# A change to a kernel

A Trainium2 kernel in Tile for eight cores. Each change is traced through the code before it is run; then its result is given, and at the end why.

## The inputs

From the reference program:

~~~python
D_MODEL = 1024
BATCH = 1
SEQ = 256
DEPTH = 2
HEAD_DIM = 64
H_A = 4
H_B = 4
H_C = 8
D_MIX = (H_A + H_B + H_C) * HEAD_DIM
IDX_HEADS = 8
IDX_DIM = 64
TOPK_MAX = 256
DILATIONS = ((128, 1), (512, 4), (2048, 16))
Q_BLOCK = 128
D_FF = 2816
N_MOD = 9
IN_COLS = 3 * D_MIX + IDX_HEADS * IDX_DIM + IDX_DIM + IDX_HEADS
EPS = 1e-6
kernel_name = 'hybrid_dsa_stickbreak_dilated_macaron_adaln'
_drawn_inputs = setup_float32
def setup_float32(seed: int = 0) -> dict:
    key = jax.random.key(0)
    ks = jax.random.split(key, 24)
    f32 = jnp.float32
    L, D = DEPTH, D_MODEL
    def nrm(k, shape, scale):
        return jax.random.normal(k, shape, f32) * scale
    def gain(k, shape):
        return 1.0 + 0.05 * jax.random.normal(k, shape, f32)
    return {
        'x': nrm(ks[0], (BATCH, SEQ, D), 1.0),
        'c': nrm(ks[1], (BATCH, D), 1.0),
        'w_ada': nrm(ks[2], (L, D, N_MOD * D), 0.5 * D ** -0.5),
        'b_ada': nrm(ks[3], (L, N_MOD * D), 0.02),
        'norm_ffn1': gain(ks[4], (L, D)),
        'w_gate1': nrm(ks[5], (L, D, D_FF), D ** -0.5),
        'w_up1': nrm(ks[6], (L, D, D_FF), D ** -0.5),
        'w_down1': nrm(ks[7], (L, D_FF, D), D_FF ** -0.5),
        'norm_mix': gain(ks[8], (L, D)),
        'w_in': nrm(ks[9], (L, D, IN_COLS), D ** -0.5),
        'qn_a': gain(ks[10], (L, HEAD_DIM)),
        'kn_a': gain(ks[11], (L, HEAD_DIM)),
        'qn_c': gain(ks[12], (L, HEAD_DIM)),
        'kn_c': gain(ks[13], (L, HEAD_DIM)),
        'g_out': gain(ks[14], (L, D_MIX)),
        'w_out': nrm(ks[15], (L, D_MIX, D), D_MIX ** -0.5),
        'norm_ffn2': gain(ks[16], (L, D)),
        'w_gate2': nrm(ks[17], (L, D, D_FF), D ** -0.5),
        'w_up2': nrm(ks[18], (L, D, D_FF), D ** -0.5),
        'w_down2': nrm(ks[19], (L, D_FF, D), D_FF ** -0.5),
    }
def setup_float32(seed=0):
    import zlib
    import numpy as np
    out = dict(_drawn_inputs(seed))
    spreads = {}
    factors = {'norm_ffn1': 3.479,
     'qn_a': 6.543,
     'kn_a': 7.548,
     'qn_c': 5.5,
     'kn_c': 6.939,
     'norm_ffn2': 4.286}
    for name, (base, spread) in spreads.items():
        noise = np.random.default_rng([zlib.crc32(name.encode()), seed]).standard_normal(out[name].shape)
        drawn = base * np.exp(spread * noise) if base else spread * noise
        out[name] = jnp.asarray(drawn.astype(out[name].dtype))
    for name, factor in factors.items():
        out[name] = (out[name] * factor).astype(out[name].dtype)
    return out
def setup_inputs():
    return {k: jnp.asarray(v).astype(jnp.bfloat16) for k, v in setup_float32(0).items()}
~~~

## The kernel

This version passes the check below. Parts that the changes do not touch are left out, as marked.

~~~python
import contextlib
import numpy as np
import concourse.bass as bass
from concourse import mybir
BF = mybir.dt.bfloat16
H16 = mybir.dt.float16
F32 = mybir.dt.float32
I32 = mybir.dt.int32
ALU = mybir.AluOpType
ACT = mybir.ActivationFunctionType
AX = mybir.AxisListType
GROUPS = [list(range(8))]
# ... lines 13 to 15 left out
EPS = 1e-6
# ... lines 17 to 33 left out
def _consts():
    slopes = np.exp2(-8.0 * np.arange(1, 13, dtype=np.float32) / 12).astype(np.float32)
    i = np.arange(12)
    sa, sc = slopes[i % 3 == 2], slopes[i % 3 != 2]
    T = np.arange(256)
    dist = (T[:, None] - T[None, :])
    causal = dist >= 0
# ... lines 41 to 49 stand in the diff
    def split(b):
        b = np.maximum(b, -60000.0)
        hi = b.astype(np.float16)
        return np.stack([hi, (b - hi.astype(np.float32)).astype(np.float16)], axis=-2)
    ba = np.zeros((8, 128, 256), np.float32)
    bc = np.zeros((8, 128, 384), np.float32)
    cnt = (dist <= 128) * 1 + (dist % 4 == 0) * 1 + (dist % 16 == 0) * 1
    cnt = np.where(causal, cnt, 0)
    lc = np.where(cnt > 0, np.log(np.maximum(cnt, 1)), NEG).astype(np.float32)
    for r in range(8):
        h = r % 2
        full = np.where(causal, -sa[r // 2] * dist, NEG).astype(np.float32)
        ba[r] = full[h * 128:(h + 1) * 128]
        full = np.where(cnt > 0, -sc[r] * dist, 0).astype(np.float32) + lc
        bc[r, :, 0:128] = full[0:128, 0:128]
        bc[r, :, 128:384] = full[128:256]
# ... lines 66 to 78 left out
def _body(tc, ins, out):
    nc = tc.nc
    cn = {k: nc.inline_tensor(v, name="c_" + k) for k, v in _consts().items()}
    with contextlib.ExitStack() as es:
        pool = es.enter_context(tc.sbuf_pool(name="sb", bufs=1))
        rot = es.enter_context(tc.sbuf_pool(name="rot", bufs=1))
        ps = es.enter_context(tc.psum_pool(name="ps", bufs=1))
        def mm_tile(shape, dt=F32, name="mm"):
            return ps.tile(shape, dt, name=name, tag="mm", bufs=6)
        def sm_tile(shape, dt=F32, name="sm"):
            return ps.tile(shape, dt, name=name, tag="sm", bufs=2)
        def tmp(shape, dt, name, bufs=1):
            return rot.tile(shape, dt, name=name, tag=name, bufs=bufs)
        def mm(*a, **k):
            return nc.tensor.matmul(*a, **k)
# ... lines 94 to 96 left out
        def start(dst, src, after=None):
# ... lines 98 to 115 left out
        def load_const(name, shape, src, dt):
            t = pool.tile(shape, dt, name=name)
            dma(t[:], src)
            return t
# ... lines 120 to 126 left out
        def table(fn):
            nc.scalar.activation(scr2[:], scr[:], fn)
# ... lines 129 to 134 left out
        ident16 = pool.tile([128, 128], H16, name="ident16")
        identb = pool.tile([128, 128], BF, name="identb")
        identf = pool.tile([128, 128], F32, name="identf")
# ... lines 138 to 165 left out
        def load_in(l, part):
            w = ins["w_in"][l]
            ti, th = win[l]
# ... lines 169 to 172 left out
            else:
                dma(ti[:, :, 576:648], w[:, 1280:1352].rearrange("(j p) f -> p j f", p=128))
                dma(ti[:, :, 512:576], w[:, bass.ds(hd * 64 + 1608, 64)].rearrange("(j p) f -> p j f", p=128))
                for dst, off, idx in ((0, 0, hd), (64, 2120, pid), (128, 256, hd), (192, 2632, pid),
                                      (256, 512, hd), (320, 1864, hd), (384, 3144, pid), (448, 1352, hd)):
                    dma(th[:, :, dst:dst + 64], w[:, bass.ds(idx * 64 + off, 64)].rearrange("(j p) f -> p j f", p=128))
        def load_out(l):
            t = pool.tile([128, 12, 128], BF, name=f"wo{l}")
# ... lines 181 to 184 left out
        gu, wd, win, wo = {}, {}, {}, {}
        gu[0, 1] = load_gu(0, 1)
        issue(3)
        pid = nc.partition_id()
        hf = pid % 2
        hd = pid // 2
        wd[0, 1] = load_down(0, 1)
        load_ada(0, 2, 5)
# ... lines 193 to 199 stand in the diff
        nc.vector.memset(phalf[:], -0.5)
# ... lines 201 to 206 stand in the diff
            t = mm_tile([128, 512], name="warm")
            for i in range(n):
                mm(t[:], lhsT=ident16[:], rhs=wz[:], start=True, stop=True)
        def exchange(dst, src, stream, **kw):
            with tc.collective(replica_groups=GROUPS, shared_outs=[dst], sems=1, stream=stream) as cc:
                (recv,) = cc.sems
                inc = cc.remote_dma_broadcast_einops(dst, src, remote_sem=recv, **kw)
                cc.wait_inc(recv, inc, acquire=[dst])
        def gather(dst, src, stream):
            exchange(dst, src, stream, repeat="R p f -> S p R f")
        def a2a(dst, src, stream):
            exchange(dst, src, stream, rearrange="R p S f -> S p R f")
        md = {l: pool.tile([128, 9], F32, name=f"md{l}") for l in range(2)}
        gain = {l: pool.tile([128, 3], F32, name=f"gain{l}") for l in range(2)}
        gates = {l: pool.tile([128, 3], F32, name=f"gate{l}") for l in range(2)}
# ... lines 222 to 228 stand in the diff
            mods_mm.append(x)
            ms_ = pool.tile([128, 8, nm], F32, name="ms" + name)
            nc.scalar.copy(ms_[:], p[:].rearrange("p m b -> p b m"))
            mr = pool.tile([128, 8, nm], F32, name="mr" + name)
            a2a(mr[:], ms_[:], "M")
            return mr
        def mods_recv(l, mr, nm, name, spans):
            red = pool.tile([128, nm], F32, name="red" + name)
            first = nc.vector.tensor_reduce(out=red[:], in_=mr[:].rearrange("p r m -> p m r"), axis=AX.X, op=ALU.add)
# ... lines 238 to 242 left out
        def gain_cols(l, s0, s1):
            nc.vector.scalar_tensor_tensor(out=gain[l][:, s0:s1], in0=md[l][:, 3 * s0 + 1:3 * s1 - 1:3], scalar=1.0,
                                           in1=colt[:, 18 + 2 * s0 + l:17 + 2 * s1 + l:2], op0=ALU.add, op1=ALU.mult)
# ... lines 246 to 267 left out
        def x_first(l, s, h):
            pay = col_pay()
            sq = tmp([128, 128], BF, "sq", 2)
            nc.scalar.activation(sq[:], xT[h][:], ACT.Square)
            nc.vector.tensor_scalar(out=pay[:, 0:128], in0=xT[h][:], scalar1=gain[l][:, s:s + 1], scalar2=None, op0=ALU.mult)
            nc.vector.tensor_copy(pay[:, 128:130], md[l][:, 3 * s:3 * s + 1].to_broadcast([128, 2]))
            return pay, sq
        def x_send(ctx, h, rcv):
            pay, sq = ctx
            st = sm_tile([128, 1], name="st")
            mm(st[:], lhsT=sq[:], rhs=cst[:], start=True, stop=True)
            x = nc.vector.tensor_scalar(out=pay[:, 130:132].bitcast(F32), in0=st[:], scalar1=EPS / 8, scalar2=None, op0=ALU.add)
            gather(rcv[:, h].bitcast(I32), pay[:].bitcast(I32), "AB"[h])
            return x
        sh = {}
        def shift_cols(l):
            p = pool.tile([128, 2], H16, name=f"shp{l}")
            nc.vector.tensor_copy(p[:], md[l][:, 3:4].to_broadcast([128, 2]))
            sh[l] = pool.tile([128, 8, 2], H16, name=f"sh{l}")
            gather(sh[l][:].bitcast(I32), p[:].bitcast(I32), "M")
        def new_rcv(l, s):
# ... lines 289 to 295 stand in the diff
            rb = [None, None]
            def r_first(h):
                ms = tmp([128, 1], F32, "msf", 2)
                nc.vector.tensor_reduce(out=ms[:], in_=rcv[:, h, :, 130:132].bitcast(F32).rearrange("p k c -> p c k"), axis=AX.X, op=ALU.add)
                rc = tmp([128, 1], F32, "rcf", 2)
                nc.gpsimd.tensor_tensor(out=rc[:], in0=ms[:], in1=phalf[:, 0:1], op=ALU.pow)
                return rc
            pend = []
            def block(h, b, rc=None, mid=None):
                o, n = MB[b]
                p = mm_tile([128, 2, 129], name="pgu")
                first = None
                for q, w in enumerate((wg, wu)):
# ... lines 309 to 313 left out
                if rc is not None:
                    rp = sm_tile([128, 128], name="rp")
# ... lines 316 to 318 left out
                bc = tmp([128, 2], F32, "bcol", 3)
# ... lines 320 to 331 left out
            def flush():
                if pend:
                    pend.pop()()
# ... lines 335 to 348 left out
            def finish(h, rs):
# ... lines 350 to 360 left out
                nl, ns, nr = nxt
                box = []
                def a():
                    acc = mm_tile([128, 128], name="acc")
                    for k in range(8):
                        mm(acc[:], lhsT=ident16[:], rhs=rs[:, k, :], start=(k == 0), stop=(k == 7))
                    residual(acc[:], l, s, h)
                    box.append(x_first(nl, ns, h))
                def b():
                    return x_send(box[0], h, nr)
                return a, b
            rc = r_first(0)
            issue(loads[0], block(0, 0, rc))
            prev[0]()
            block(0, 1, None, lambda: issue(loads[1], prev[1]()))
            block(0, 2)
# ... lines 377 to 384 stand in the diff
            block(1, 0, rc)
            block(1, 1)
            if post:
# ... lines 388 to 473 stand in the diff
            ki2 = tmp([128, 256], H16, "ki2")
# ... lines 475 to 560 stand in the diff
            def wdiag(hh, eng):
# ... lines 562 to 572 stand in the diff
                for g in range(2):
                    for q in range(2):
                        ksrc = (ki2 if q == 0 else KK)[64 * q:64 * q + 64, :]
# ... lines 576 to 597 stand in the diff
                    m8 = tmp([128, 8], F32, "m8", 2)
                    nc.vector.max(out=m8[:], in_=wk[:])
                    yield m8
                    if it < 7:
                        nwk = tmp([128, 256], F32, "wk", 2)
                        nc.vector.match_replace(out=nwk[:], in_to_replace=m8[:], in_values=wk[:], imm_value=-3.0e38)
                        wk = nwk
                        yield None
            tk = topk()
            def step(n):
                r = None
# ... lines 609 to 650 stand in the diff
            sto = tmp([128, 4], F32, "sto")
            pbt = mm_tile([128, 2, 128], H16, name="pbt")
            for b in range(2):
                nc.tensor.transpose(pbt[:, b, :], ab[:, b * 128:(b + 1) * 128], ident16[:])
            ptb = tmp([128, 2, 128], H16, "ptb")
            nc.scalar.copy(ptb[:], pbt[:])
            pob = mm_tile([128, 192], name="pob")
            for b in range(2):
                mm(pob[64:128, 0:128], lhsT=V[:, b, 64:128], rhs=ptb[:, b, :], start=(b == 0), stop=(b == 1))
            pobq = sm_tile([128, 64], name="pobq")
            for b in range(2):
# ... lines 662 to 692 stand in the diff
            mm(poc[:, 0:128], lhsT=V[:, 0, 128:192], rhs=ptc[:, 0, :], start=True, stop=True)
            for b in range(2):
                mm(poc[:, 128:256], lhsT=V[:, b, 128:192], rhs=ptc[:, 1 + b, :], start=(b == 0), stop=(b == 1))
            pocq = sm_tile([128, 2, 64], name="pocq")
# ... lines 697 to 712 stand in the diff
            rlb = sm_tile([128, 64], name="rlb")
            for t in range(2):
# ... lines 715 to 727 stand in the diff
            for b in range(2):
                mm(poaq[:], lhsT=pta[b][:], rhs=V[:, b, 0:64], start=(b == 0), stop=(b == 1))
            poa = mm_tile([128, 64], name="poa")
            for t in range(2):
                for b in range(2):
                    mm(poa[64 * t:64 * t + 64, :], lhsT=V[:, b, 0:64], rhs=pta[b][:, 64 * t:64 * t + 64], start=(b == 0), stop=(b == 1))
            pay2 = tmp([128, 68], H16, "pay2")
            nc.scalar.activation(sqo[:], poaq[:], ACT.Square, scale=rls[:, 3:4], accum_out=sto[:, 3:4])
            nc.vector.scalar_tensor_tensor(out=pay2[:, 0:64], in0=poa[:], scalar=gcol[:, 2 + l:3 + l], in1=rlbs[:], op0=ALU.mult, op1=ALU.mult)
            nc.vector.scalar_tensor_tensor(out=pay2[:, 64:68].bitcast(F32), in0=sto[:, 3:4].to_broadcast([128, 2]), scalar=EPS / 4,
                                           in1=hmask[:], op0=ALU.add, op1=ALU.mult)
            od = pool.tile([128, 8, 68], H16, name=f"od{l}", tag="od")
# ... lines 740 to 749 stand in the diff
            pyc = [mm_tile([128, 128], name="pyc") for _ in range(2)]
            pyb = [mm_tile([128, 128], name="pyb") for _ in range(2)]
            pya = [mm_tile([128, 128], name="pya") for _ in range(2)]
            nc.vector.tensor_reduce(out=so[:, 0:4], in_=oc[:, :, 256:264].bitcast(F32).rearrange("p k c -> p c k"), axis=AX.X, op=ALU.add)
            rsqrt(ro[:, 0:4], so[:, 0:4], 4)
            def heads_cb(h):
                for k in range(8):
                    mm(pyc[h][:], lhsT=oc[0:64, k, hs[h]], rhs=wo[l][0:64, k, :], start=(k == 0), stop=(k == 7))
                    if k % 2 == 0:
                        mm(pyb[h][:], lhsT=oc[64:128, k + h, 0:128], rhs=wo[l][64:128, 4 + k // 2, :], start=(k == 0), stop=(k == 6))
            def heads_a(h):
                for kk in range(4):
                    for t in range(2):
                        w = wo[l][0:64, 8 + kk, :] if t == 0 else wo[l][64:128, kk, :]
                        x = mm(pya[h][64 * t:64 * t + 64, :], lhsT=od[64 * t:64 * t + 64, 2 * kk + h, 0:64], rhs=w, start=(kk == 0), stop=(kk == 3))
                return x
            def scale_cb(h):
                nc.scalar.mul(y3[h][:, 0, :], pyc[h][:], ro[:, h:h + 1])
                nc.vector.tensor_scalar(out=y3[h][:, 1, :], in0=pyb[h][:], scalar1=ro[:, 2 + h:3 + h], scalar2=None, op0=ALU.mult)
            pyt = [None, None]
            def join(h, gs):
                for g in gs:
# ... lines 772 to 786 stand in the diff
            join(1, (2,))
            residual(pyt[0][:], l, 1, 0)
            c0 = x_first(nxt[0], nxt[1], 0)
            residual(pyt[1][:], l, 1, 1)
            x_send(c0, 0, nxt[2])
            c1 = x_first(nxt[0], nxt[1], 1)
            table(ACT.Silu)
            issue(loads2, x_send(c1, 1, nxt[2]))
            warm(2)
        mods_recv(0, mra, 2, "a", ((0, 2),))
        gain_cols(0, 0, 1)
        rcv = new_rcv(0, 0)
        for h in range(2):
            nc.vector.tensor_scalar(out=pay0[h][:, 0:128], in0=xT[h][:], scalar1=gain[0][:, 0:1], scalar2=None, op0=ALU.mult)
            x = nc.vector.tensor_copy(pay0[h][:, 128:130], md[0][:, 0:1].to_broadcast([128, 2]))
            x = x_send((pay0[h], sq0[h]), h, rcv)
# ... lines 803 to 806 left out
        gcol = pool.tile([128, 4], F32, name="gcol")
        gam = pool.tile([128, 2], F32, name="gam")
        for dst, off, idx in ((0, 512, pid), (64, 256, hd)):
            nc.scalar.dma_start(out=rows[32:34, dst:dst + 64], in_=ins["g_out"][:, bass.ds(idx * 64 + off, 64)])
        for dst in (0, 64):
# ... lines 812 to 815 left out
        def hook0():
# ... lines 817 to 819 left out
            def post():
# ... lines 821 to 828 left out
            return post
        def hook0b():
            mrd = mods_send(0, [5, 6, 7, 8], "d")
            def post():
# ... lines 833 to 835 left out
            return post
        mrc = []
        def hook1a():
            mrc.append(mods_send(1, list(range(9)), "c"))
        def hook1():
            mods_recv(1, mrc[0], 9, "c", ((0, 9),))
            shift_cols(1)
            gain_cols(1, 0, 3)
            gate_cols(1, 0, 3)
# ... lines 845 to 853 stand in the diff
                maskb = load_const("maskb", [128, 256], cn["maskb"][bass.ds(hf, 1)].rearrange("o p f -> (o p) f"), H16)
                biasc = load_const("biasc", [128, 2, 384], cn["biasc"][bass.ds(pid, 1)].rearrange("o p s f -> (o p) s f"), H16)
                biasa = load_const("biasa", [128, 2, 256], cn["biasa"][bass.ds(pid, 1)].rearrange("o p s f -> (o p) s f"), H16)
                load_ada(0, 5, 7)
                load_ada(0, 7, 9)
                ada[1] = pool.tile([128, 9216], BF, name="ada1")
# ... lines 860 to 864 left out
                n1 = len(todo)
                gu[1, 1] = load_gu(1, 1)
                wd[1, 1] = load_down(1, 1)
                win[1] = alloc_in(1)
                load_in(1, 1)
                load_in(1, 0)
                wo[1] = load_out(1)
            else:
                gu[1, 2] = load_gu(1, 2)
# ... lines 874 to 880 stand in the diff
            else:
                end = ffn(1, 2, 2, rcv2, None, nop)
                end[0]()
~~~

## The check

Each version is built for the chip and then run in the instruction-level simulator with its race detector on. The run must end, and the outputs must be finite and agree with the reference within bounds. A version can fail by a data race, a semaphore race, a deadlock, NaN or inf, wrong values, a read of memory that it has not written, or a refusal by the build. The simulator fills memory that was never written with NaN and refuses most reads of bytes that still belong to an earlier tile. Tile gives a tile its slot at its first write; tiles of one tag take their slots in the order in which the code first writes them, while other ready work may be reordered; a deadlock over slots is found when the kernel is built.

## Change 1, to the kernel above

~~~diff
--- before.py
+++ after.py
@@ -41,9 +41,9 @@
     c = {}
     c["identf"] = np.eye(128, dtype=np.float32)
     c["ident16"] = np.eye(128, dtype=np.float16)
-    blk = np.zeros((128, 2), np.float32)
-    blk[:64, 0] = 1
-    blk[64:, 1] = 1
+    blk = np.zeros((128, 128), np.float16)
+    blk[:64, :64] = 1 / 64
+    blk[64:, 64:] = 1 / 64
     c["blk"] = blk
     im = np.where(causal, -T[None, :] * 1e-25, NEG).astype(np.float32)
     c["idxmask"] = im.reshape(2, 128, 256)
@@ -193,7 +193,7 @@
         win[0] = alloc_in(0)
         load_in(0, 1)
         load_in(0, 0)
-        blk = load_const("blk", [128, 2], cn["blk"][:, :], F32)
+        blk = load_const("blk", [128, 128], cn["blk"][:, :], H16)
         cst = pool.tile([128, 1], BF, name="cst")
         nc.vector.memset(cst[:], 1.0 / 1024)
         phalf = pool.tile([128, 8], F32, name="phalf")
@@ -201,6 +201,8 @@
         gsc = pool.tile([128, 3], F32, name="gsc")
         nc.vector.memset(gsc[:], 0.5)
         nc.vector.memset(gsc[:, 1:2], 1.0)
+        cmean = pool.tile([128, 128], BF, name="cmean")
+        nc.vector.memset(cmean[:], 1.0 / 128)
         wz = pool.tile([128, 512], H16, name="wz")
         nc.vector.memset(wz[:], 0.0)
         def warm(n):
@@ -222,7 +224,7 @@
         mods_mm = []
         def mods_send(l, ms, name):
             nm = len(ms)
-            p = sm_tile([128, nm, 8], name="pm" + name)
+            p = (mm_tile if l else sm_tile)([128, nm, 8], name="pm" + name)
             for i, m in enumerate(ms):
                 for b in range(8):
                     x = mm(p[:, i, b:b + 1], lhsT=ada[l][:, m * 1024 + b * 128:m * 1024 + b * 128 + 128], rhs=cond[:], start=True, stop=True)
@@ -289,7 +291,7 @@
             return pool.tile([128, 2, 8, PW], H16, name=f"rcv{l}{s}", tag=f"rcv{s}")
         def residual(p, l, s, h):
             nc.vector.scalar_tensor_tensor(out=xT[h][:], in0=p, scalar=gates[l][:, s:s + 1], in1=xT[h][:], op0=ALU.mult, op1=ALU.add)
-        def ffn(l, i, s, rcv, nxt, prev, loads=(0, 0, 0, 0), hook=None, pre=None):
+        def ffn(l, i, s, rcv, nxt, prev, loads=(0, 0, 0, 0), hook=None):
             wg, wu = gu[l, i]
             d = wd[l, i]
             hid = [tmp([128, 3, 128], H16, "hid", 2) for _ in range(2)]
@@ -377,8 +379,6 @@
             if nxt is None:
                 dgate = tmp([128, 128], H16, "dgate")
                 nc.vector.tensor_scalar(out=dgate[:], in0=ident16[:], scalar1=gates[l][:, s:s + 1], scalar2=None, op0=ALU.mult)
-            if pre:
-                pre[0]()
             fA = finish(0, down(0))
             rc = r_first(1)
             post = hook() if hook else None
@@ -388,86 +388,59 @@
                 post()
             fA[0]()
             block(1, 2, None, fA[1])
-            if pre:
-                pre[1]()
+            flush()
+            if i == 1:
+                nc.scalar.preload_act_table_set("natural_log_exp_and_others")
             return finish(1, down(1))
-        def bias_cols(l, blocks, name):
-            nb = len(blocks)
-            pb = mm_tile([128, nb], name="pb")
-            for i, (w, o, n) in enumerate(blocks):
-                for j in range(8):
-                    mm(pb[0:n, i:i + 1], lhsT=w[:, j, o:o + n], rhs=sh[l][:, j, 0:1],
-                       start=(j == 0 and i == 0), stop=(j == 7), skip_group_check=True)
-            bc = tmp([128, nb], F32, "bc" + name)
-            for i, (w, o, n) in enumerate(blocks):
-                if i == 0 or n < 128:
-                    k = sum(x[2] == n for x in blocks)
-                    nc.scalar.copy(bc[0:n, i:i + k], pb[0:n, i:i + k])
-            bd = tmp([128, nb, 128], H16, "bd" + name)
-            for i, (w, o, n) in enumerate(blocks):
-                nc.vector.tensor_scalar(out=bd[0:n, i, :], in0=ident16[0:n, :], scalar1=bc[0:n, i:i + 1], scalar2=None, op0=ALU.mult)
-            return bd
-        def bias_row(l, parts):
-            br = tmp([1, 200], H16, "brow")
-            p = mm_tile([1, 200], name="pbr")
-            d0 = 0
-            for i, (w, o, n) in enumerate(parts):
-                for j in range(8):
-                    mm(p[:, d0:d0 + n], lhsT=sh[l][:, j, 0:1], rhs=w[:, j, o:o + n],
-                       start=(j == 0 and i == 0), stop=(j == 7), skip_group_check=True)
-                d0 += n
-            nc.scalar.copy(br[:, 0:d0], p[:, 0:d0])
-            return br
-        def bias_kq(l, box):
-            ti, th = win[l]
-            box.append(bias_cols(l, ((th, 0, 128), (th, 128, 128), (ti, 512, 128), (th, 448, 64)), "k"))
-        def bias_v(l, box):
-            ti, th = win[l]
-            box.append(bias_row(l, ((th, 256, 192), (ti, 640, 8))))
-        def bias_i(l, box):
-            ti, th = win[l]
-            box.append(bias_cols(l, [(ti, b * 128, 128) for b in range(4)], "i"))
+        def diag(dst, n, col):
+            nc.vector.tensor_scalar(out=dst, in0=ident16[0:n, 0:n], scalar1=col, scalar2=None, op0=ALU.mult)
         def rsqrt(dst, src, n):
             t = tmp([128, n], F32, "ln", 2)
             nc.scalar.activation(t[:], src, ACT.Ln)
             nc.scalar.activation(dst, t[:], ACT.Exp, scale=-0.5)
-        def mix(l, rm, nxt, prev, bias, loads, loads2, hook, hook2):
+        def mix(l, rm, nxt, prev, loads, loads2, hook, hook2):
             ti, th = win[l]
-            ms, rc, rinv, e2, pkk = ([None, None] for _ in range(5))
+            rm_st = rm[:, :, :, 130:132].bitcast(F32)
+            ms, rc = [None, None], [None, None]
             rib = tmp([128, 256], H16, "rib")
             rbq = tmp([128, 256], F32, "rbq")
-            rib_q = rib[:, bass.ds(hf * 128, 128)]
+            msr = tmp([128, 256], BF, "msr")
+            qsl = bass.ds(hf * 128, 128)
             hs = (slice(0, 128), slice(128, 256))
             def own(j):
                 return rm[:, bass.ds(hf, 1), j, 0:128].rearrange("p o t -> p (o t)")
             def stats(h):
                 ms[h] = tmp([128, 1], F32, "ms", 2)
-                nc.vector.tensor_reduce(out=ms[h][:], in_=rm[:, h, :, 130:132].bitcast(F32).rearrange("p k c -> p c k"), axis=AX.X, op=ALU.add)
+                nc.vector.tensor_reduce(out=ms[h][:], in_=rm_st[:, h].rearrange("p k c -> p c k"), axis=AX.X, op=ALU.add)
+            def spread(h):
+                rp = sm_tile([128, 128], name="rp2")
+                mm(rp[:], lhsT=ms[h][:].to_broadcast([128, 128]), rhs=identf[:], start=True, stop=True)
+                ln = tmp([128, 128], F32, "lnm", 2)
+                nc.scalar.activation(ln[:], rp[:], ACT.Ln)
+                nc.scalar.activation(rib[:, hs[h]], ln[:], ACT.Exp, scale=0.5)
+                nc.scalar.activation(rbq[:, hs[h]], ln[:], ACT.Exp, scale=-0.5)
+                nc.scalar.mul(msr[:, hs[h]], rp[:], EPS)
+            def col_rc(h):
                 rc[h] = tmp([128, 1], F32, "rc", 2)
                 rsqrt(rc[h][:], ms[h][:], 1)
-                e2[h] = tmp([128, 1], F32, "e2", 2)
-                nc.vector.tensor_scalar(out=e2[h][:], in0=ms[h][:], scalar1=EPS, scalar2=None, op0=ALU.mult)
-                rinv[h] = tmp([128, 1], F32, "rinv", 2)
-                nc.vector.tensor_mul(rinv[h][:], ms[h][:], rc[h][:])
-            def spread(h):
-                rp = sm_tile([128, 256], name="rp2")
-                mm(rp[:, 128:256], lhsT=rinv[h][:].to_broadcast([128, 128]), rhs=identf[:], start=True, stop=False, skip_group_check=True)
-                mm(rp[:, 0:128], lhsT=rc[h][:].to_broadcast([128, 128]), rhs=identf[:], start=False, stop=True, skip_group_check=True)
-                nc.scalar.copy(rib[:, hs[h]], rp[:, 128:256])
-                nc.scalar.copy(rbq[:, hs[h]], rp[:, 0:128])
-            def proj_kk(h):
+            def proj_kk(h, n):
+                p = mm_tile([128, n], name="pkk")
                 for j in range(8):
-                    x = mm(pkk[h][:], lhsT=ti[:, j, 512:640], rhs=rm[:, h, j, 0:128], start=(j == 0), stop=False, skip_group_check=True)
+                    x = mm(p[:], lhsT=ti[:, j, 512:640], rhs=rm[:, h, j, 0:n], start=(j == 0), stop=False, skip_group_check=True)
                     if h == 1 and j == 0:
                         issue(loads, x)
-            def proj_qk(h, qs=(0, 1)):
-                for q in qs:
+                return p
+            def proj_qk(h, n):
+                p = mm_tile([128, 2, n], name="pqk")
+                for q in range(2):
                     for j in range(8):
-                        mm(pqk[:, q, hs[h]], lhsT=th[:, j, q * 128:q * 128 + 128], rhs=rm[:, h, j, 0:128],
-                           start=(h == 0 and q == 0 and j == 0), stop=False, skip_group_check=True)
+                        mm(p[:, q, :], lhsT=th[:, j, q * 128:q * 128 + 128], rhs=rm[:, h, j, 0:n],
+                           start=(q == 0 and j == 0), stop=False, skip_group_check=True)
+                return p
             def proj_v(h):
                 for j in range(8):
                     mm(pv[:, h, :], lhsT=rm[:, h, j, 0:128], rhs=th[:, j, 256:448], start=(h == 0 and j == 0), stop=False, skip_group_check=True)
+                rank1(pv[:, h, :], rib[0:1, hs[h]], br[:, 0:192])
             def rank1(dst, lhsT, rhs):
                 mm(dst, lhsT=lhsT, rhs=rhs, start=False, stop=True, skip_group_check=True)
             KK = tmp([128, 256], H16, "KK")
@@ -475,86 +448,85 @@
             QK = tmp([128, 2, 256], H16, "QK")
             Q1, K1 = QK[:, 0, :], QK[:, 1, :]
             V = tmp([128, 2, 192], H16, "V")
-            def evac_kk(h):
-                nc.vector.tensor_mul(KK[:, hs[h]], pkk[h][:], rbq[:, hs[h]])
-                nc.vector.tensor_mul(ki2[0:64, hs[h]], pkk[h][64:128, :], rbq[64:128, hs[h]])
+            def evac_kk(h, p):
+                nc.vector.tensor_mul(KK[:, hs[h]], p[:, 0:128], rbq[:, hs[h]])
+                nc.vector.tensor_mul(ki2[0:64, hs[h]], p[64:128, 0:128], rbq[64:128, hs[h]])
             def evac_v(h):
                 nc.scalar.mul(V[:, h, :], pv[:, h, :], rc[h][:])
-            def norm0(h):
-                sqk = tmp([128, 2, 128], F32, "sqk", 2)
-                nc.scalar.activation(sqk[:], pqk[:, :, hs[h]], ACT.Square)
+            def norm_sq(p):
+                sqk = tmp([128, 2, 128], BF, "sqk", 2)
+                nc.scalar.activation(sqk[:], p[:, :, 0:128], ACT.Square)
                 return sqk
-            def norm1(h, sqk):
-                pn = sm_tile([128, 4], name="pn")
+            def norm_rs(h, sqk):
+                pn = sm_tile([128, 2, 128], name="pn")
+                mm(pn[:], lhsT=blk[:], rhs=sqk[:], start=True, stop=False, skip_group_check=True)
                 for q in range(2):
-                    mm(pn[:, 2 * q:2 * q + 2], lhsT=sqk[:, q, :], rhs=blk[:], start=True, stop=True)
-                nv = tmp([128, 4], F32, "nv", 2)
-                nc.vector.tensor_scalar(out=nv[:], in0=pn[:], scalar1=1.0 / 64, scalar2=e2[h][:], op0=ALU.mult, op1=ALU.add)
-                nr = tmp([128, 4], F32, "nr", 2)
-                rsqrt(nr[:], nv[:], 4)
-                return nr
-            def norm2(h, nr):
-                nk2 = tmp([128, 4, 64], F32, "nk2", 2)
-                nc.scalar.copy(nk2[:], nr[:].unsqueeze(2).to_broadcast([128, 4, 64]))
-                pnb = sm_tile([128, 2, 128], name="pnb")
-                for q in range(2):
-                    mm(pnb[:, q, :], lhsT=nk2[:, 2 * q:2 * q + 2, :].rearrange("p a b -> p (a b)"), rhs=identf[:], start=True, stop=True)
+                    mm(pn[:, q, :], lhsT=cmean[:], rhs=msr[:, hs[h]], start=False, stop=True, skip_group_check=True)
                 nb = tmp([128, 2, 128], F32, "nb", 2)
-                nc.scalar.mul(nb[:, 0, :], pnb[:, 0, :], gam[:, l:l + 1])
-                nc.scalar.copy(nb[:, 1, :], pnb[:, 1, :])
+                nc.scalar.activation(nb[:], pn[:], ACT.Ln)
+                nc.scalar.activation(nb[:], nb[:], ACT.Exp, scale=-0.5)
                 return nb
-            table(ACT.Ln)
-            pkk[0] = mm_tile([128, 128], name="pkk")
-            proj_kk(0)
+            def norm_mul(h, p, nb):
+                nc.vector.scalar_tensor_tensor(out=QK[:, 0, hs[h]], in0=p[:, 0, 0:128], scalar=gam[:, l:l + 1], in1=nb[:, 0, :], op0=ALU.mult, op1=ALU.mult)
+                nc.vector.tensor_mul(QK[:, 1, hs[h]], p[:, 1, 0:128], nb[:, 1, :])
+            kA = proj_kk(0, 129)
             stats(0)
-            pqk = mm_tile([128, 2, 256], name="pqk")
-            proj_qk(0)
-            fresh = not bias
+            qA = proj_qk(0, 129)
+            bc = tmp([128, 3], F32, "bck")
+            nc.scalar.copy(bc[:, 0:1], kA[:, 128:129])
+            nc.scalar.copy(bc[:, 1:3], qA[:, :, 128])
+            bd = tmp([128, 3, 128], H16, "bdk")
+            for i in range(3):
+                diag(bd[:, i, :], 128, bc[:, i:i + 1])
+            prev[0]()
+            pbr = mm_tile([1, 200], name="pbr")
+            for w, o, n, d in ((th, 256, 192, 0), (ti, 640, 8, 192)):
+                for j in range(8):
+                    mm(pbr[:, d:d + n], lhsT=sh[l][:, j, 0:1], rhs=w[:, j, o:o + n], start=(d == 0 and j == 0), stop=(j == 7), skip_group_check=True)
+            br = tmp([1, 200], H16, "brow")
             spread(0)
-            if fresh:
-                bias_kq(l, bias)
-            prev[0]()
             prev[1]()
-            if fresh:
-                bias_v(l, bias)
-            bd, br = bias[:2]
-            rank1(pkk[0][:], bd[:, 2, :], rib[:, hs[0]])
-            evac_kk(0)
+            nc.scalar.copy(br[:], pbr[:])
+            rank1(kA[:, 0:128], bd[:, 0, :], rib[:, hs[0]])
+            evac_kk(0, kA)
             for q in range(2):
-                rank1(pqk[:, q, hs[0]], bd[:, q, :], rib[:, hs[0]])
-            sqA = norm0(0)
+                rank1(qA[:, q, 0:128], bd[:, 1 + q, :], rib[:, hs[0]])
+            sqA = norm_sq(qA)
+            col_rc(0)
             pv = mm_tile([128, 2, 192], name="pv")
             proj_v(0)
-            rank1(pv[:, 0, :], rib[0:1, hs[0]], br[:, 0:192])
+            nbA = norm_rs(0, sqA)
+            norm_mul(0, qA, nbA)
             evac_v(0)
-            if fresh:
-                bias_i(l, bias)
-            else:
-                warm(2)
-            bi = bias[2]
-            pkk[1] = mm_tile([128, 128], name="pkk")
-            proj_kk(1)
+            QI = [(ti, b * 128, 128) for b in range(4)] + [(th, 448, 64)]
+            pb = mm_tile([128, 5], name="pb")
+            for i, (w, o, n) in enumerate(QI):
+                for j in range(8):
+                    mm(pb[0:n, i:i + 1], lhsT=w[:, j, o:o + n], rhs=sh[l][:, j, 0:1], start=(i == 0 and j == 0), stop=(j == 7), skip_group_check=True)
+            bci = tmp([128, 5], F32, "bci")
+            nc.scalar.copy(bci[:, 0:4], pb[:, 0:4])
+            nc.scalar.copy(bci[0:64, 4:5], pb[0:64, 4:5])
             stats(1)
+            kB = proj_kk(1, 128)
+            bi = tmp([128, 5, 128], H16, "bdi")
+            for i, (w, o, n) in enumerate(QI):
+                diag(bi[0:n, i, 0:n], n, bci[0:n, i:i + 1])
             pqi = [mm_tile([128, 2, 128], name="pqi") for _ in range(2)]
             def proj_qi(b):
                 for j in range(8):
                     mm(pqi[b // 2][:, b % 2, :], lhsT=ti[:, j, b * 128:b * 128 + 128], rhs=own(j), start=(b % 2 == 0 and j == 0), stop=False, skip_group_check=True)
             def bias_qi(b):
-                rank1(pqi[b // 2][:, b % 2, :], bi[:, b, :], rib_q)
+                rank1(pqi[b // 2][:, b % 2, :], bi[:, b, :], rib[:, qsl])
+            spread(1)
             proj_qi(0)
-            proj_qi(1)
             pwi = sm_tile([128, 8], name="pwi")
             for j in range(8):
                 mm(pwi[:], lhsT=own(j), rhs=ti[:, j, 640:648], start=(j == 0), stop=False)
-            spread(1)
-            proj_qi(2)
-            rank1(pkk[1][:], bd[:, 2, :], rib[:, hs[1]])
-            mm(pwi[:], lhsT=rib[0:1, bass.ds(hf * 128, 128)], rhs=br[:, 192:200], start=False, stop=True)
-            evac_kk(1)
+            mm(pwi[:], lhsT=rib[0:1, qsl], rhs=br[:, 192:200], start=False, stop=True)
+            proj_qi(1)
+            rank1(kB[:], bd[:, 0, :], rib[:, hs[1]])
             bias_qi(0)
             bias_qi(1)
-            qi = tmp([128, 4, 128], H16, "qi")
-            nc.scalar.copy(qi[:, 0:2], pqi[0][:])
             wsel = tmp([128, 8], F32, "wsel")
             nc.vector.tensor_copy(wsel[:], pwi[:])
             wdg = tmp([128, 8, 128], H16, "wdg")
@@ -562,11 +534,16 @@
                 for h in hh:
                     eng.tensor_scalar(out=wdg[:, h, :], in0=ident16[:], scalar1=wsel[:, h:h + 1], scalar2=None, op0=ALU.mult)
             wdiag((5, 7), nc.gpsimd)
+            wdiag((0, 2), nc.vector)
+            evac_kk(1, kB)
+            qi = tmp([128, 4, 128], H16, "qi")
+            nc.scalar.copy(qi[:, 0:2], pqi[0][:])
+            proj_qi(2)
             proj_qi(3)
             bias_qi(2)
             bias_qi(3)
             nc.scalar.copy(qi[:, 2:4], pqi[1][:])
-            wdiag((0, 2, 1, 3), nc.vector)
+            wdiag((1, 3, 4, 6), nc.vector)
             rl = tmp([128, 8, 256], H16, "rl")
             for gp in range(2):
                 pr = [mm_tile([128, 2, 256], name="pr") for _ in range(2)]
@@ -576,22 +553,23 @@
                         mm(pr[q][:, g, :], lhsT=qi[64 * q:64 * q + 64, 2 * gp + g, :], rhs=ksrc, start=True, stop=True)
                 nc.vector.tensor_scalar(out=rl[:, 4 * gp:4 * gp + 3:2, :], in0=pr[0][:], scalar1=0.0, scalar2=None, op0=ALU.max)
                 nc.scalar.activation(rl[:, 4 * gp + 1:4 * gp + 4:2, :], pr[1][:], ACT.Relu)
-                if gp == 0:
-                    wdiag((4, 6), nc.vector)
             pqb = sm_tile([128, 128], name="pqb")
             for j in range(8):
                 mm(pqb[0:64, :], lhsT=th[:, j, 448:512], rhs=own(j), start=(j == 0), stop=False)
-            mm(pqb[0:64, :], lhsT=bd[0:64, 3, 0:64], rhs=rib[0:64, bass.ds(hf * 128, 128)], start=False, stop=True)
+            mm(pqb[0:64, :], lhsT=bi[0:64, 4, 0:64], rhs=rib[0:64, qsl], start=False, stop=True)
+            qbr = tmp([128, 128], F32, "qbr")
+            nc.scalar.copy(qbr[0:64, :], pqb[0:64, :])
+            qb = tmp([128, 128], H16, "qb")
+            nc.gpsimd.tensor_tensor(out=qb[0:64, :], in0=qbr[0:64, :], in1=rbq[0:64, qsl], op=ALU.mult)
+            qB = proj_qk(1, 128)
+            for q in range(2):
+                rank1(qB[:, q, :], bd[:, 1 + q, :], rib[:, hs[1]])
+            sqB = norm_sq(qB)
             psc = sm_tile([128, 256], name="psc")
-            for i, h in enumerate((0, 2, 1, 3, 4, 6, 5, 7)):
+            for i, h in enumerate((0, 2, 1, 3, 5, 7, 4, 6)):
                 mm(psc[:], lhsT=wdg[:, h, :], rhs=rl[:, h, :], start=(i == 0), stop=(i == 7))
             S = tmp([128, 256], F32, "S")
             nc.vector.tensor_add(S[:], psc[:], idxmask[:])
-            qbr = tmp([128, 128], F32, "qbr")
-            nc.scalar.copy(qbr[0:64, :], pqb[0:64, :])
-            nrA = norm1(0, sqA)
-            qb = tmp([128, 128], H16, "qb")
-            nc.gpsimd.tensor_tensor(out=qb[0:64, :], in0=qbr[0:64, :], in1=rbq[0:64, bass.ds(hf * 128, 128)], op=ALU.mult)
             def topk():
                 wk = S
                 for it in range(8):
@@ -609,42 +587,52 @@
                 for _ in range(n):
                     r = next(tk)
                 return r
-            proj_qk(1)
-            for q in range(2):
-                rank1(pqk[:, q, hs[1]], bd[:, q, :], rib[:, hs[1]])
-            sqB = norm0(1)
-            nbA = norm2(0, nrA)
-            step(2)
-            nc.vector.tensor_mul(QK[:, :, hs[0]], pqk[:, :, hs[0]], nbA[:])
+            nbB = norm_rs(1, sqB)
             pz = mm_tile([128, 256], name="pz")
             mm(pz[:], lhsT=ident16[:], rhs=maskb[:], start=True, stop=False)
             mm(pz[:], lhsT=qb[0:64, :], rhs=KK[0:64, ::-1], start=False, stop=True)
+            step(2)
             zc = tmp([128, 256], F32, "tz")
             nc.vector.tensor_scalar(out=zc[:], in0=pz[:], scalar1=640.0, scalar2=None, op0=ALU.min)
-            uu = tmp([128, 256], F32, "uu")
+            norm_mul(1, qB, nbB)
             nc.scalar.activation(zc[:], zc[:], ACT.Exp, scale=0.125)
             nc.scalar.activation(zc[:], zc[:], ACT.Ln, bias=1.0)
+            uu = tmp([128, 256], F32, "uu")
             nc.scalar.activation(uu[:], zc[:], ACT.Exp, scale=-1.0)
-            step(2)
-            nrB = norm1(1, sqB)
-            proj_v(1)
-            rank1(pv[:, 1, :], rib[0:1, hs[1]], br[:, 0:192])
-            step(2)
-            pp = tmp([128, 257], F32, "pp")
-            nc.gpsimd.memset(pp[:, 0:1], 1.0)
-            nc.vector.tensor_tensor_scan(out=pp[:, 1:257], data0=uu[:], data1=uu[:], initial=1.0, op0=ALU.mult, op1=ALU.bypass)
-            ab = tmp([128, 256], H16, "ab")
-            nc.gpsimd.tensor_tensor(out=ab[:, ::-1], in0=pp[:, 0:256], in1=pp[:, 1:257], op=ALU.subtract)
-            post = hook() if hook else None
             pl = mm_tile([128, 384], name="pl")
             for i in range(2):
                 mm(pl[:], lhsT=ident16[:], rhs=biasc[:, i, :], start=(i == 0), stop=False, skip_group_check=True)
             pa = mm_tile([128, 256], name="pa")
             for i in range(2):
                 mm(pa[:], lhsT=ident16[:], rhs=biasa[:, i, :], start=(i == 0), stop=False, skip_group_check=True)
-            nbB = norm2(1, nrB)
+            mm(pl[:, 0:128], lhsT=Q1[64:128, 0:128], rhs=K1[64:128, 0:128], start=False, stop=True, skip_group_check=True)
+            mm(pl[:, 128:384], lhsT=Q1[64:128, 128:256], rhs=K1[64:128, :], start=False, stop=True, skip_group_check=True)
+            mm(pa[:], lhsT=Q1[0:64, qsl], rhs=K1[0:64, :], start=False, stop=True, skip_group_check=True)
+            proj_v(1)
+            col_rc(1)
+            step(2)
+            mx = tmp([128, 3], F32, "mx")
+            lsum = tmp([128, 3], F32, "lsum")
+            rls = tmp([128, 4], F32, "rls")
+            pc = tmp([128, 384], H16, "pc")
+            dg = tmp([128, 2, 128], H16, "dg")
+            QB = ((0, 128), (128, 256))
+            for q, (o, n) in enumerate(QB):
+                nc.vector.tensor_reduce(out=mx[:, q:q + 1], in_=pl[:, o:o + n], axis=AX.X, op=ALU.max, negate=True)
             evac_v(1)
-            nc.vector.tensor_mul(QK[:, :, hs[1]], pqk[:, :, hs[1]], nbB[:])
+            for q, (o, n) in enumerate(QB):
+                nc.scalar.activation(pc[:, o:o + n], pl[:, o:o + n], ACT.Exp, bias=mx[:, q:q + 1], accum_out=lsum[:, q:q + 1])
+            step(1)
+            pp = tmp([128, 257], F32, "pp")
+            nc.gpsimd.memset(pp[:, 0:1], 1.0)
+            nc.vector.tensor_tensor_scan(out=pp[:, 1:257], data0=uu[:], data1=uu[:], initial=1.0, op0=ALU.mult, op1=ALU.bypass)
+            ab = tmp([128, 256], H16, "ab")
+            nc.gpsimd.tensor_tensor(out=ab[:, ::-1], in0=pp[:, 0:256], in1=pp[:, 1:257], op=ALU.subtract)
+            step(2)
+            nc.vector.reciprocal(rls[:, 0:2], lsum[:, 0:2])
+            for q in range(2):
+                nc.scalar.mul(dg[:, q, :], ident16[:], rls[:, q:q + 1])
+            post = hook() if hook else None
             pay = tmp([128, 264], H16, "payo")
             nc.gpsimd.memset(pay[64:128, 128:256], 0.0)
             sqo = tmp([128, 64], F32, "sqo", 2)
@@ -662,31 +650,10 @@
                 mm(pobq[:], lhsT=ptb[:, b, :], rhs=V[:, b, 64:128], start=(b == 0), stop=(b == 1))
             nc.scalar.mul(pay[64:128, 0:128], pob[64:128, 0:128], gcol[64:128, l:l + 1])
             nc.scalar.activation(sqo[:], pobq[:], ACT.Square, scale=1.0 / 16, accum_out=sto[:, 2:3])
-            mm(pl[:, 0:128], lhsT=Q1[64:128, 0:128], rhs=K1[64:128, 0:128], start=False, stop=True, skip_group_check=True)
-            mm(pl[:, 128:384], lhsT=Q1[64:128, 128:256], rhs=K1[64:128, :], start=False, stop=True, skip_group_check=True)
-            mm(pa[:], lhsT=Q1[0:64, bass.ds(hf * 128, 128)], rhs=K1[0:64, :], start=False, stop=True, skip_group_check=True)
-            warm(5)
-            step(3)
-            mx = tmp([128, 3], F32, "mx")
-            lsum = tmp([128, 3], F32, "lsum")
-            rls = tmp([128, 4], F32, "rls")
-            pc = tmp([128, 384], H16, "pc")
-            dg = tmp([128, 2, 128], H16, "dg")
-            QB = ((0, 128), (128, 256))
-            for q, (o, n) in enumerate(QB):
-                nc.vector.tensor_reduce(out=mx[:, q:q + 1], in_=pl[:, o:o + n], axis=AX.X, op=ALU.max, negate=True)
-            for q, (o, n) in enumerate(QB):
-                nc.scalar.activation(pc[:, o:o + n], pl[:, o:o + n], ACT.Exp, bias=mx[:, q:q + 1], accum_out=lsum[:, q:q + 1])
-            step(4)
-            nc.vector.reciprocal(rls[:, 0:2], lsum[:, 0:2])
-            for q in range(2):
-                nc.scalar.mul(dg[:, q, :], ident16[:], rls[:, q:q + 1])
-            m8 = step(2)
             pct = mm_tile([128, 3, 128], name="pct")
             mm(pct[:, 0, :], lhsT=pc[:, 0:128], rhs=dg[:, 0, :], start=True, stop=True)
             for b in range(2):
                 mm(pct[:, 1 + b, :], lhsT=pc[:, 128 + b * 128:256 + b * 128], rhs=dg[:, 1, :], start=True, stop=True)
-            warm(1)
             ptc = tmp([128, 3, 128], H16, "ptc")
             nc.scalar.copy(ptc[:], pct[:])
             poc = mm_tile([64, 256], name="poc")
@@ -697,16 +664,24 @@
             mm(pocq[:, 0, :], lhsT=ptc[:, 0, :], rhs=V[:, 0, 128:192], start=True, stop=True)
             for b in range(2):
                 mm(pocq[:, 1, :], lhsT=ptc[:, 1 + b, :], rhs=V[:, b, 128:192], start=(b == 0), stop=(b == 1))
+            step(5)
+            nc.vector.scalar_tensor_tensor(out=pay[:, 260:264].bitcast(F32), in0=sto[:, 2:3].to_broadcast([128, 2]), scalar=EPS / 4,
+                                           in1=hmask[:], op0=ALU.add, op1=ALU.mult)
+            nc.scalar.mul(pay[0:64, 0:256], poc[:], gcol[0:64, l:l + 1])
+            for h in range(2):
+                nc.scalar.activation(sqo[:], pocq[:, h, :], ACT.Square, scale=512.0 ** -0.5, accum_out=sto[:, h:h + 1])
+            step(2)
+            nc.vector.tensor_scalar(out=pay[:, 256:260].bitcast(F32), in0=sto[:, 0:2], scalar1=EPS / 8, scalar2=None, op0=ALU.add)
+            oc = pool.tile([128, 8, 264], H16, name=f"oc{l}", tag="oc")
+            gather(oc[:].bitcast(I32), pay[:].bitcast(I32), "A")
+            m8 = step(1)
             mb = tmp([128, 256], F32, "mb")
             nc.vector.tensor_scalar(out=mb[:], in0=S[:], scalar1=m8[:, 7:8], scalar2=NEG, op0=ALU.is_lt, op1=ALU.mult)
             la2 = tmp([128, 256], F32, "la2")
             nc.vector.tensor_tensor_reduce(out=la2[:], in0=pa[:], in1=mb[:], scale=-1.0, scalar=3.0e38, op0=ALU.add, op1=ALU.min, accum_out=mx[:, 2:3])
             pac = tmp([128, 256], H16, "pac")
             nc.scalar.activation(pac[:], la2[:], ACT.Exp, bias=mx[:, 2:3], scale=-1.0, accum_out=lsum[:, 2:3])
-            nc.vector.tensor_scalar(out=pay[0:64, 0:256], in0=poc[:], scalar1=gcol[0:64, l:l + 1], scalar2=None, op0=ALU.mult)
             nc.vector.reciprocal(rls[:, 2:3], lsum[:, 2:3])
-            for h in range(2):
-                nc.scalar.activation(sqo[:], pocq[:, h, :], ACT.Square, scale=512.0 ** -0.5, accum_out=sto[:, h:h + 1])
             pat = [mm_tile([128, 128], H16, name="pat") for _ in range(2)]
             for b in range(2):
                 nc.tensor.transpose(pat[b][:], pac[:, b * 128:(b + 1) * 128], ident16[:])
@@ -715,13 +690,8 @@
                 mm(rlb[64 * t:64 * t + 64, :], lhsT=rls[:, 2:3].to_broadcast([128, 64]), rhs=identf[:, 64 * t:64 * t + 64], start=True, stop=True)
             pta = [tmp([128, 128], H16, "pta", 2) for _ in range(2)]
             nc.vector.tensor_copy(pta[0][:], pat[0][:])
-            nc.vector.tensor_copy(pta[1][:], pat[1][:])
+            nc.scalar.copy(pta[1][:], pat[1][:])
             nc.vector.tensor_scalar(out=rls[:, 3:4], in0=rls[:, 2:3], scalar1=1.0 / 16, scalar2=None, op0=ALU.mult)
-            nc.vector.tensor_scalar(out=pay[:, 256:260].bitcast(F32), in0=sto[:, 0:2], scalar1=EPS / 8, scalar2=None, op0=ALU.add)
-            nc.vector.scalar_tensor_tensor(out=pay[:, 260:264].bitcast(F32), in0=sto[:, 2:3].to_broadcast([128, 2]), scalar=EPS / 4,
-                                           in1=hmask[:], op0=ALU.add, op1=ALU.mult)
-            oc = pool.tile([128, 8, 264], H16, name=f"oc{l}", tag="oc")
-            gather(oc[:].bitcast(I32), pay[:].bitcast(I32), "A")
             rlbs = tmp([128, 64], F32, "rlbs")
             nc.scalar.copy(rlbs[:], rlb[:])
             poaq = sm_tile([128, 64], name="poaq")
@@ -740,10 +710,6 @@
             gather(od[:].bitcast(I32), pay2[:].bitcast(I32), "B")
             if post:
                 post()
-            if hook2:
-                hook2()
-            else:
-                warm(4)
             so = tmp([128, 6], F32, "so")
             ro = tmp([128, 6], F32, "ro")
             y3 = [tmp([128, 3, 128], H16, "y3", 2) for _ in range(2)]
@@ -772,15 +738,17 @@
                     mm(pyt[h][:], lhsT=y3[h][:, g, :], rhs=ident16[:], start=(g == 0), stop=(g == 2))
             heads_cb(0)
             heads_cb(1)
-            nc.vector.tensor_reduce(out=so[:, 4:6], in_=od[:, :, 64:68].bitcast(F32).rearrange("p k c -> p c k"), axis=AX.X, op=ALU.add)
-            rsqrt(ro[:, 4:6], so[:, 4:6], 2)
             for h in range(2):
                 scale_cb(h)
-            heads_a(0)
-            heads_a(1)
             for h in range(2):
                 pyt[h] = sm_tile([128, 128], name="pyt")
                 join(h, (0, 1))
+            if hook2:
+                hook2()
+            nc.vector.tensor_reduce(out=so[:, 4:6], in_=od[:, :, 64:68].bitcast(F32).rearrange("p k c -> p c k"), axis=AX.X, op=ALU.add)
+            rsqrt(ro[:, 4:6], so[:, 4:6], 2)
+            heads_a(0)
+            heads_a(1)
             nc.vector.tensor_scalar(out=y3[0][:, 2, :], in0=pya[0][:], scalar1=ro[:, 4:5], scalar2=None, op0=ALU.mult)
             nc.scalar.mul(y3[1][:, 2, :], pya[1][:], ro[:, 5:6])
             join(0, (2,))
@@ -845,9 +813,7 @@
         end = nop
         for l in range(2):
             rm = new_rcv(l, 1)
-            bias = []
-            end = ffn(l, 1, 0, rcv, (l, 1, rm), end, (0, 0, 10, 3) if l == 0 else (2, 3, 5, 0), hook0 if l == 0 else None,
-                      None if l == 0 else (lambda: bias_kq(1, bias), lambda: (bias_v(1, bias), bias_i(1, bias))))
+            end = ffn(l, 1, 0, rcv, (l, 1, rm), end, (0, 0, 10, 3) if l == 0 else (2, 3, 5, 0), hook0 if l == 0 else None)
             if l == 0:
                 hmask = load_const("hmask", [128, 2], cn["hmask"][bass.ds(pid, 1)].rearrange("o p f -> (o p) f"), F32)
                 idxmask = load_const("idxmask", [128, 256], cn["idxmask"][bass.ds(hf, 1)].rearrange("o p f -> (o p) f"), F32)
@@ -874,7 +840,7 @@
                 wd[1, 2] = load_down(1, 2)
                 n1 = None
             rcv2 = new_rcv(l, 2)
-            mix(l, rm, (l, 2, rcv2), end, bias, n1, 4 if l == 0 else 0, hook0b if l == 0 else None, hook1a if l == 0 else None)
+            mix(l, rm, (l, 2, rcv2), end, n1, 4 if l == 0 else 0, hook0b if l == 0 else None, hook1a if l == 0 else None)
             if l == 0:
                 rcv = new_rcv(1, 0)
                 end = ffn(0, 2, 2, rcv2, (1, 0, rcv), nop, (3, 0, 6, 0), hook1)
~~~

### Trace

1. The hunks, in order.
   - `_consts`: `blk` becomes a [128,128] fp16 block matrix of 1/64. It is loaded as H16.
   - `cmean` is a new bf16 tile of 1/128.
   - `mods_send` takes an `mm` tile when l is 1.
   - `ffn` loses `pre`, gains `flush()` and preloads a table set when i is 1.
   - The `bias_*` helpers go and `diag` arrives.
   - `mix` is rewritten at the front: `msr`, `spread`, `col_rc`, `kA`/`qA` of width 129, `pbr`, `pb`, `norm_*`.
   - The pl/pa softmax, the top-k steps, the `pay`/`oc` block and `hook2` move.
   - The call sites drop `bias`.

2. Signatures. `ffn` takes eight arguments ending in `hook`, and the printed calls pass at most eight. `mix(l, rm, nxt, prev, loads, loads2, hook, hook2)` receives `l, rm, (l,2,rcv2), end, n1, 4 or 0, hook0b, hook1a`. The positions agree.

3. Does column 128 of `rm` hold the shift? `x_first` writes `pay[:, 128:130]` from `md[l][:, 3*s]`, with s=1 here, and `gather` carries it to every j. `proj_kk(0,129)` therefore puts W^T·shift in `kA[:,128]`, and `qA[:,:,128]` holds two such columns. `bc[:,0]` is the kk bias and `bc[:,1:3]` the q and k biases. `rank1` uses `bd[:,0]` for kA and kB, and `bd[:,1+q]` for qA and qB. The indices match.

4. Written bits. In qA only q=0, j=0 starts, clearing the bank; q=1 then overwrites clear columns and later j add. The tile takes 2·129·4 = 1032 bytes, within a bank. `pbr` starts at d=0, and columns 192:200 find clear bits. `pb` starts with a 128-row output, so all four quadrants are cleared; column 4 uses rows 0:64, and only `pb[0:64,4:5]` is read. `pv` starts once, at h=0; `proj_v(1)` comes much later, but no other tile can own that bank before `evac_v(1)`. Each group comes out right.

5. `norm_rs`. The first matmul writes all 256 columns of `pn` with start, giving the mean of squares per 64-row half, already spread over that half. The `cmean` matmuls add (1/128)·Σ msr. `rp[m,n]` equals ms[n] on every row, so the sum is EPS·ms[n]. The old value was pn/64 + EPS·ms, the same. `Exp(-0.5·Ln)` gives the inverse root. Are the fp16 `blk` and bf16 `sqk` legal together? The surviving `mm(pyc[h][:], lhsT=oc..., rhs=wo...)` pairs H16 with BF, and fp32 is paired only with fp32 in `spread`. Rounding `sqk` to bf16 costs about 2^-9 per term, averaged over 64.

6. `spread`: `rib = exp(0.5 ln ms)` and `rbq = exp(-0.5 ln ms)` replace ms·rc and rc. Both halves are written before use: `rib[:,qsl]` may select either half, and its first reads (`bias_qi`, the `pwi` rank-1) follow `spread(1)`. `msr[:,hs[1]]` is written there too, before `norm_rs(1)`. ms contains the added EPS, so Ln never sees zero.

7. Operand rules. `norm_mul` has one PSUM tensor (`p`) with `nb` and `gam` in SBUF; `evac_kk` has one PSUM input. The Trainium skill's PSUM page says a VectorE instruction may take at most one tensor input from PSUM, and each of these keeps to it. GpSimd still sees only SBUF: `qbr`, `rbq`, `pp`, `ident16`.

8. `mm` slots, six. First writes: kA, qA, acc (from `prev[0]`), pbr, pv, pb, making six. kB needs one back: kA ends at `evac_kk(0)`, acc at its residual, pbr at the copy into `br`, and all precede kB. pqi0 and pqi1 follow, with pv, kB and pb at most beside them. The four pr tiles come in pairs with pv held. At pa the live ones are pv, qB, pz, pl, pa: five. After `evac_v(1)`, pa remains beside pbt and pob; then pct, poc, pat ×2, poaq (sm), poa. No wait circles back.

9. `sm` slots, two. rp2, st, pn, rp2, pwi, pqb, psc, pn, optionally pmd, pobq, pocq, rlb, poaq: each has its reader printed before the second next first write. `pyt[0]` and `pyt[1]` then occupy both until the residuals. Could `hook2` hang between them? `hook1a` calls `mods_send(1, ...)`, now `mm_tile`, and with only pyc/pyb ahead, pmc finds one of the two free slots; pya comes after `scale_cb` has read pyc and pyb. The `st` of `x_send(c0...)` follows both residuals. That closes the question, and `heads_a` needs no `sm` tile.

10. Top-k generator. It yields 8 values of m8 and 7 of None, 15 in all, the final m8 being the fifteenth. Steps: 2+2+1+2+5+2+1 = 15. `m8 = step(1)` therefore receives the eighth maximum group, giving the 64th value in `m8[:,7:8]`.

11. `pay` coverage before the gather. Rows 64:128 take columns 0:128 from `pob` and 128:256 from the memset. Rows 0:64 take 0:256 from `poc`. 260:264 uses `sto[:,2:3]`, written by the `pobq` activation earlier; 256:260 uses `sto[:,0:2]`, written by the `pocq` activations just above. All 264 columns are written. `ptc`, `dg` and `pc` are produced before pct.

12. Indexer diagonals: (5,7), (0,2), (1,3,4,6) cover all eight heads before `psc` reads them. `bi[0:64,4,0:64]` is written by `diag` with n=64, exactly what `pqb` reads.

13. Collectives. `oc` goes on stream "A" before `od` on "B", as before. `hook2` puts its all-to-all on "M" after `hook0b`'s, the earlier order, and `hook1` consumes it in the next `ffn`. The `ada[1]` loads are counted in `n1` and issued at kB, ahead of `hook2`; the body of `issue` is left out.

14. Table set. `natural_log_exp_and_others` holds exp and ln per the ScalarE page of the Trainium skill; `table(ACT.Silu)` still precedes the second FFN. `flush()` guards with `if pend`. SBUF: `msr`, `lnm`, `cmean`, `bdi` add roughly 3 KiB, while `nk2`, half of `sqk` and the old `bd` tiles go. There is no net growth.

15. Forecast. The riskiest change is `hook2` between the two held `pyt` banks, closed by `(mm_tile if l else sm_tile)`. The next is the K-row bias column, closed by the `pay[:, 128:130]` write. No fault was found in the printed lines; a pass is expected, with residual doubt over the table preload call and bf16 statistics.

Verdict before the run: it passes the check (chance of passing: 85 in 100).

### Result

The version passed the check.

## Why change 1 passed

A near version deadlocked:

~~~text
concourse.bass_interp.DeadlockException: Deadlock detected!
Tile pmc_1208 (needed by I-1209, InstMatmult from kernel.py::93) is waiting for a slot of tag 'sm' of pool 'ps' (bufs=2); all of that tag's slots are held by pyt_1202, pyt_1205.
If the tiles on a line above must be live at the same time, raise bufs= for their tag or give some of them another tag.
Core 0, ins I-1210, InstMatmult from kernel.py::93 deadlocked waiting for instruction I-1209, InstMatmult from kernel.py::93 to start in instruction I-1210
Core 0, ins I-1211, InstMatmult from kernel.py::93 deadlocked waiting for instruction I-1209, InstMatmult from kernel.py::93 to start in instruction I-1211
[cut]
~~~

From that version to this one:

~~~diff
--- before.py
+++ after.py
@@ -225,5 +225,5 @@
         def mods_send(l, ms, name):
             nm = len(ms)
-            p = sm_tile([128, nm, 8], name="pm" + name)
+            p = (mm_tile if l else sm_tile)([128, nm, 8], name="pm" + name)
             for i, m in enumerate(ms):
                 for b in range(8):
~~~

The easiest place to break is `hook2()`, moved between `join(h, (0, 1))` and `heads_a(0)`.

By then `pyt[0]` and `pyt[1]` have been written and hold both slots of tag `sm` (`bufs=2`). They are freed only after `join(0, (2,))` and `join(1, (2,))` and the two residuals. Those joins read `y3[h][:, 2, :]`, which comes from `pya`, and `heads_a` is written after the hook.

In the first layer's `mix` the hook is `hook1a`, which calls `mods_send(1, ...)`. With `sm_tile`, its `pmc` needs a slot that only later code frees. The near version's message names this: `pmc_1208` waits for tag `sm`, held by `pyt_1202, pyt_1205`, and later matmuls wait behind I-1209.

The one differing line, `(mm_tile if l else sm_tile)`, moves `pmc` to tag `mm` with six slots. `pyc` and `pyb` take four there, so `pmc` has a slot and `pya` can follow once slots are read out.

The rule, two slots shared by tiles first written in code order, comes from the code, the message and what is said under "The check". In the version before the change `hook2()` ran before either `pyt` was written, so `sm_tile` was harmless there.

On a chip. No chip run of this version is shown, and a pass in the simulator leaves that open.

The trace in hindsight. The forecast was right. Step 9 decided it: it asked whether the hook could hang between the two held `pyt` tiles and found the `mm_tile` line that prevents it.

Step 11 has one false clause, which changed nothing: `ptc` is not produced before `pct`, since `nc.scalar.copy(ptc[:], pct[:])` copies it out of `pct`; only `pc` and `dg` come before. Step 8's five at `pa` is an upper bound, since the last reads of `qB` and `pz` are written before `pl`. Recounted: the top-k steps sum to 15, `qA` takes 1032 bytes, and `msr`, `lnm`, `cmean` and `bdi` come to 3072 bytes.

The pass settles, for the simulator, the doubts of step 15 over the table preload and the bf16 statistics. Step 13 rested on the left-out body of `issue`.

To carry over. When a hook that allocates a PSUM tile is moved between the first and the last write of tiles that fill its tag, check whether the hook's tile can get a slot before those tiles are freed.
